# A change to a kernel

A Trainium2 kernel in raw Bass. Each change is traced through the code before it is run; then its result is given, and at the end why.

## The inputs

From the reference program:

~~~python
D_MODEL = 1024
BATCH = 1
SEQ = 512
DEPTH = 2
GRID_W = 64
CTX_LEN = 256
N_MIXERS = 2
N_A_LAYERS = (DEPTH + 1) // 2
N_B_LAYERS = DEPTH // 2
CHUNK = 64
EPS = 1e-6
N_MOD = 6
A_HEADS = 8
A_DK = D_MODEL // 16
A_DV = D_MODEL // 8
A_PROJ = 2 * A_HEADS * A_DK + 2 * A_HEADS * A_DV + 4 * A_HEADS
CONV_W = 5
B_HEADS = 8
B_DK = D_MODEL // B_HEADS
B_DV = D_MODEL // B_HEADS
B_PROJ = 2 * B_HEADS * B_DK + 2 * B_HEADS * B_DV
ROPE_BASE = 10000.0
N_EXPERTS = 16
EXPERT_FF = D_MODEL
CAPACITY_FACTOR = 2
DEPTH_2 = 1
MIX_WIDTH = D_MODEL
DA_HEADS = 4
DA_QK_DIM = 64
DA_V_DIM = 2 * DA_QK_DIM
DA_WIDTH = DA_HEADS * DA_V_DIM
GLA_HEADS = 4
GLA_V_DIM = 64
GLA_K_DIM = GLA_V_DIM // 2
GLA_WIDTH = GLA_HEADS * GLA_V_DIM
GLA_GATE_RANK = 16
GLA_GATE_NORM = 16.0
GLA_CHUNK = 64
POOL_WINDOWS = (2, 4, 8, 16)
POOL_GROUPS = 4
POOL_WIDTH = MIX_WIDTH - DA_WIDTH - GLA_WIDTH
POOL_GROUP_DIM = POOL_WIDTH // POOL_GROUPS
DA_Q_COLS = DA_HEADS * 2 * DA_QK_DIM
DA_V_COLS = DA_WIDTH
def setup_inputs(seed=0):
    out = dict(first_inputs(seed))
    for name, value in second_inputs(seed + 1).items():
        if name != "x":
            out[name + "_2"] = value
    return out
def setup_inputs(seed=0):
    import zlib
    import numpy as np
    out = dict(_drawn_inputs(seed))
    spreads = {}
    factors = {'norm_mix_g': 4.553,
     'norm_ffn_g': 4.888,
     'mlstm_conv_b': 8.0,
     'mlstm_igate_b': 8.0,
     'mlstm_head_norm_g': 5.833,
     'ret_group_norm_g': 8.0,
     'lambda_vecs_2': 5.166,
     'gla_gate_b_2': 5.596}
    for name, (base, spread) in spreads.items():
        noise = np.random.default_rng([zlib.crc32(name.encode()), seed]).standard_normal(out[name].shape)
        drawn = base * np.exp(spread * noise) if base else spread * noise
        out[name] = jnp.asarray(drawn.astype(out[name].dtype))
    for name, factor in factors.items():
        out[name] = (out[name] * factor).astype(out[name].dtype)
    return out
~~~

## The kernel

This version passes the check below. Parts that the changes do not touch are left out, as marked.

~~~python
from contextlib import ExitStack
import numpy as np
import concourse.bass as bass
from concourse import mybir
F32 = mybir.dt.float32
U32 = mybir.dt.uint32
ACT = mybir.ActivationFunctionType
ALU = mybir.AluOpType
AX_X = mybir.AxisListType.X
P = 128
D = 1024
KT = D // P
LAT, CTX = 512, 256
TOK = LAT + CTX
LT, CT = LAT // P, CTX // P
TT = LT + CT
# ... lines 17 to 19 left out
HEADS = 8
A_DK, DV = 64, 128
# ... lines 22 to 65 left out
    def __init__(self, eng, sem, at=0):
        self.eng, self.sem, self.at = eng, sem, at
# ... lines 68 to 83 left out
        self.ones = sb("ones", [P, P])
    def col(self, name, n=0):
        return self.vec[:, VEC_AT[name] + n, :]
    def cols(self, name, n):
        at = VEC_AT[name]
        return self.vec[:, at:at + n, 0]
def square_sums(ctx, nc, K, name, parts, ready, sq=None, pairs=False):
    if sq is None:
        sq = ctx.enter_context(nc.sbuf_tensor(f"{name}_sq", [P, 2, TOK], F32))
    def squares(act, sig, c=None):
# ... lines 94 to 104 left out
        step = Steps(pool, sig["sq_summed"])
# ... lines 106 to 116 left out
        self.first = [0]
# ... lines 118 to 121 left out
        self.sig = Signals(nc, name)
        self.landed = [self.sig[f"landed_{s}"] for s in range(self.SLOTS)]
        self.at = 0
# ... lines 125 to 133 left out
    def fill(self, sp, free, limit=None):
# ... lines 135 to 148 left out
class Modulations:
    def __init__(self, nc, ctx, K, dram, sig, name, parts):
        sb = lambda n, s: ctx.enter_context(nc.sbuf_tensor(f"{name}_{n}", s, F32))
        pb = lambda n, s: ctx.enter_context(nc.psum_tensor(f"{name}_{n}", s, F32))
        self.K, self.dram, self.sig, self.parts = K, dram, sig, parts
        self.w = sb("ada_w", [P, KT, D])
        self.row = sb("ada_row", [P, D // 4])
        self.ps, self.ps_t = pb("ada_ps", [P, 512]), pb("ada_pst", [P, 512])
    def products(self, pe, n, landed):
        sig = self.sig
# ... lines 159 to 173 left out
        sig, K = self.sig, self.K
# ... lines 175 to 177 left out
        at = VEC_AT["ada_b"] + layer * 48 + part * KT
        bias = K.vec[:, at:at + KT, 0].rearrange("p (c b) -> p c b", b=2)
# ... lines 180 to 193 left out
    def __init__(self, nc, ctx, K, dram, sig, name, parts, room=None, blocks=None):
        sb = lambda n, s: ctx.enter_context(nc.sbuf_tensor(f"{name}_{n}", s, F32))
        self.K, self.dram, self.sig, self.parts = K, dram, sig, parts
        self.w = (sb("ada_w", [P, 2, D])[:] if room is None else room).rearrange("p q (c n) -> p q c n", c=4) \
            if blocks is None else blocks
        self.row = sb("ada_row", [P, D // 4])
        self.bank = bank = ctx.enter_context(nc.psum_tensor(f"{name}_ada_ps", [P, 512], F32))
# ... lines 201 to 208 left out
        sig = self.sig
# ... lines 210 to 219 left out
    def turn(self, pe, n):
        pe.wait_ge(self.sig["ada_row"], n + 1)
        for b in range(2):
            mm = pe.transpose(self.ps_t[:, b * P:(b + 1) * P], self.row[:, b * P:(b + 1) * P], self.K.ident[:])
        mm.then_inc(self.sig["ada_turned"], 1)
# ... lines 225 to 230 left out
        self.K, self.dram, self.sig, self.rooms = K, dram, Signals(nc, "late"), (sixth, last)
# ... lines 232 to 238 left out
        self.row, self.ps, self.ps_t = row, bank[:, 0:256], bank[:, 256:512]
    def tensor(self, pe):
        sig = self.sig
# ... lines 242 to 254 left out
        dve.tensor_copy(self.row[:], self.ps).then_inc(self.sig["row"], 1)
    def finish(self, dve):
        K = self.K
        dve.wait_ge(self.sig["turned"], 1)
        turned = self.ps_t.rearrange("p (b c r) -> p c b r", b=2, c=4)
        bias = K.cols("ada_b", KT).rearrange("p (c b) -> p c b", b=2)
# ... lines 261 to 263 left out
def first_stage(nc, K, dram, prefetch):
    sig = Signals(nc, "first")
    with ExitStack() as ctx:
# ... lines 267 to 269 left out
        root = K.total[:, 0:TT, 0]
        halves = ((0, KT // 2), (KT // 2, KT))
        with nc.Block() as block:
# ... lines 273 to 300 left out
            def _(pe):
                pe.wait_ge(sig["ones"], 1)
                for k in range(KT):
                    pe.wait_ge(sig["squared"], k + 1)
                    rows = slice(32 * (k % 4), 32 * (k % 4) + 32)
                    for a, b in BOTH:
                        mm = pe.matmul(ps_q[rows, a:b], K.ones[:, 0:32], K.h[:, k, a:b], start=(k < 4), stop=(k >= 4),
                                       skip_group_check=True)
# ... lines 309 to 324 left out
def dense(nc, K, dram, name, feed, rhs, segments, evacuate, by_token=0, engine="vector", beside=None, limit=None, between=None):
# ... lines 326 to 328 left out
    sig = Signals(nc, name)
# ... lines 330 to 401 left out
def seven(nc, K, dram, name, feed, rhs, sums, evacuate, make=True, by_token=False, mods=(), room=None, on_scalar=None,
# ... lines 403 to 408 left out
    per = half // P if by_token else 1
    items = [(g, t) for g in range(groups) for t in range(per)]
    N = width if by_token else half
    sig = Signals(nc, name)
# ... lines 413 to 428 left out
    with ExitStack() as ctx:
        S = ctx.enter_context(nc.sbuf_tensor(f"{name}_s", [P, 2, 3, hk, width], F32))
        keep = ctx.enter_context(nc.sbuf_tensor(f"{name}_keep", [P, 4, N], F32))
        first, fifth, U, V = (keep[:, n] for n in range(4))
        ps = ctx.enter_context(nc.psum_tensor(f"{name}_ps", [P, 7, 512], F32))
        side = SideModulations(nc, ctx, K, dram, sig, name, mods, room) if mods else None
        bank = lambda c, n: ps[:, 6 if n == 3 else 3 * (c % 2) + n, 0:N]
# ... lines 436 to 439 left out
        with nc.Block() as block:
# ... lines 441 to 460 left out
            def _(pe):
# ... lines 462 to 465 left out
                for c, (g, t) in enumerate(items):
# ... lines 467 to 470 left out
                    for at, p in enumerate(order(c)):
# ... lines 472 to 503 left out
                        for k in range(hk):
# ... lines 505 to 507 left out
                            mm = pe.matmul(bank(c, b), lhs, mov, start=(begin and k == 0), stop=(k == hk - 1),
                                           skip_group_check=True)
# ... lines 510 to 607 left out
def silu_behind(out, width):
    def first(act, n, a, b, psum):
# ... lines 610 to 622 left out
class Norm:
    def __init__(self, K, segments, gain, shift, given=False, late=None):
        self.K, self.segments, self.gain, self.shift, self.given, self.late = K, segments, gain, shift, given, late
        self.tiles = segments[-1][1] // P
    def begin(self, nc, ctx, sig, name, ps, columns):
        self.sig, self.ps, self.columns = sig, ps, columns
        sb = lambda n, s: ctx.enter_context(nc.sbuf_tensor(f"{name}_{n}", s, F32))
        self.root = sb("norm_root", [P, TT])
# ... lines 631 to 634 left out
        K, sig = self.K, self.sig
# ... lines 636 to 645 left out
    def scalar(self, act, meanwhile=None):
        K, sig = self.K, self.sig
        if not self.given:
            act.wait_ge(sig["norm_summed"], 1)
            act.activation(self.root[:, 0:self.tiles], self.columns[:, 0:self.tiles], ACT.Sqrt, bias=K.col("eps"),
                           scale=1.0 / D).then_inc(sig["norm_root"], 1)
# ... lines 652 to 661 left out
    def vector(self, dve):
        K, sig, n = self.K, self.sig, self.tiles
        inverse = K.total[:, 0:n, 0]
        if not self.given:
            inverse = self.root[:, 0:n]
# ... lines 667 to 681 left out
class DoubleNorm:
    def __init__(self, K, once):
        self.K, self.once = K, once
    def begin(self, nc, ctx, sig, name, ps, columns):
        self.sig, self.ps = sig, ps
# ... lines 687 to 696 left out
    def scalar(self, act):
        K, sig = self.K, self.sig
        act.wait_ge(sig["norm_mean"], 1)
        act.activation(self.s[:], self.mean[:], ACT.Sqrt, bias=K.col("eps"), scale=1.0 / D).then_inc(sig["norm_root"], 1)
        act.wait_ge(sig["norm_spread"], 2)
        act.activation(self.once[:], self.ps[:, LAT:2 * LAT], ACT.Copy).then_inc(sig["once"], 1)
    def vector(self, dve):
        K, sig = self.K, self.sig
        step = Steps(dve, sig["norm_dve"])
        r = K.total[:, 0:LT, 0]
        spread = lambda col: (K.ident[:].unsqueeze(1).to_broadcast([P, LT, P]), col.unsqueeze(2).to_broadcast([P, LT, P]))
# ... lines 708 to 713 left out
        dve.tensor_tensor(self.diag[:, 0], *spread(self.s[:]), ALU.mult).then_inc(sig["norm_diag"], 1)
        dve.tensor_tensor(self.diag[:, 1], *spread(r), ALU.mult).then_inc(sig["norm_diag"], 1)
        dve.wait_ge(sig["norm_spread"], 1)
        for k in range(KT):
            dve.scalar_tensor_tensor(K.h[:, k, 0:LAT], K.x[:, k, 0:LAT], self.gains[:, k, :], self.ps[:, 0:LAT],
                                     ALU.mult, ALU.mult).then_inc(sig["normed"], 1)
        dve.wait_ge(sig["once"], 1)
def modulated_norm(K, layer, part, segments, given=False, late=None):
# ... lines 722 to 724 left out
    squares, sums = square_sums(ctx, nc, K, name, [(k, 0, width) for k in range(KT)],
                                lambda eng, sig, u: eng.wait_ge(sig["c12" if u % 2 == 0 else "c21"], u // 2 + 1), pairs=True)
    return {"scalar": squares, "gpsimd": sums}
def add_gated(K, layer, part):
    def evacuate(dve, step, n, a, b, psum, extra):
        cuts = [a] + [LAT] * (a < LAT < b) + [b]
        for a0, b0 in zip(cuts, cuts[1:]):
            gate = K.mod[:, layer, int(a0 >= LAT), (3 * part + 2) * KT + n, :]
# ... lines 733 to 738 left out
def log_sigmoid_on_vector(dve, steps, sig, key, z, y, s, t, out, scale=1.0):
    steps(dve.scalar_tensor_tensor(y, z, -1.0, z, ALU.mult, ALU.max))
    dve.sem_inc(sig[key + "_abs"], 1)
# ... lines 742 to 752 left out
def log_sigmoid_on_scalar(act, sig, key, y):
    act.wait_ge(sig[key + "_abs"], 1)
    act.activation(y, y, ACT.Exp, scale=-1.0).then_inc(sig[key + "_exp"], 1)
def route(nc, K, dram, layer, nt, streams, router, router_landed, ids, norm, prefetch):
    name = f"route{layer}"
    T = nt * P
    sig = Signals(nc, name)
    with ExitStack() as ctx:
# ... lines 761 to 773 left out
        table = sb("table", [P, 1])
        pb = lambda n, s: ctx.enter_context(nc.psum_tensor(f"{name}_{n}", s, F32))
# ... lines 776 to 884 left out
def experts_stage(nc, K, dram, layer, segments):
    nt = LT if len(segments) == 1 else TT
    both = nt == TT
# ... lines 888 to 904 left out
    with ExitStack() as ctx:
# ... lines 906 to 911 left out
        sig = Signals(nc, name)
# ... lines 913 to 923 left out
        with ExitStack() as sub:
            sbs = lambda n, s: sub.enter_context(nc.sbuf_tensor(f"{name}_{n}", s, F32))
# ... lines 926 to 933 left out
            sq = ring[:, 0:2].rearrange("p s m d -> p (s m d)").rearrange("p (n t) -> p n t", t=LAT)
            table = sbs("table", [P, 1])
# ... lines 936 to 966 left out
            with nc.Block() as block:
# ... lines 968 to 996 left out
                def _(pe):
                    def add_alone(e, batch):
# ... lines 999 to 1001 left out
                        if both:
                            for u in batch:
                                r, dt = units[u]
                                t0, t1, _, _ = streams[r]
                                for tt in range(t0, t1):
                                    pe.matmul(ps[:, room(u), (tt - t0) * P:(tt - t0 + 1) * P],
                                              acc_tok[:, tt, dt * P:(dt + 1) * P], K.ident[:], start=(tt == t0), stop=False,
                                              skip_group_check=True)
# ... lines 1010 to 1022 left out
                    def add_last(batch):
                        for u in batch:
                            if u >= BANKS:
                                pe.wait_ge(sig["summed"], u - BANKS + 1)
                        spread_result(batch, last_y, LAST % 2, bank, True, "turned")
                    def token_sums(batch):
                        for u in batch:
                            r, dt = units[u]
                            t0, t1, _, _ = streams[r]
                            pe.wait_ge(sig["squared"], u + 1)
                            for q in range(t1 - t0):
                                mm = pe.matmul(ps[32 * q:32 * q + 32, 7, r * P:(r + 1) * P], weigh[:, dt],
                                               sq[:, u % 8, q * P:(q + 1) * P], start=(u == 0), stop=(dt == KT - 1),
                                               skip_group_check=True)
# ... lines 1037 to 1084 left out
                def _(act):
                    def gate(e):
                        act.wait_ge(sig["w_used"], used_up(e, GATE))
                        if e >= 1:
                            act.wait_ge(sig["hid"], e)
                        ins = act.activation(silu[:, 0:2].rearrange("p g c -> p (g c)"), lat_ps(GATE), ACT.Silu)
                        if both:
                            ins = act.activation(silu[:, 2], ctx_ps(GATE), ACT.Silu)
                        ins.then_inc(sig["silu"], 1)
# ... lines 1094 to 1106 left out
                    for u, (r, dt) in enumerate(units):
                        t0, t1, _, _ = streams[r]
                        act.wait_ge(sig["summed"], u + 1)
                        if u >= 8:
                            act.wait_ge(sig["sq_summed"], u - 7)
                        act.activation(sq[:, u % 8, 0:span(u)], K.x[:, dt, t0 * P:t1 * P], ACT.Square).then_inc(sig["squared"], 1)
# ... lines 1113 to 1120 left out
                    act.activation(K.total[:, 0:nt, 0], sums_by_token[:, :, 0], ACT.Sqrt, bias=K.col("eps"),
                                   scale=1.0 / D).then_inc(sig["root"], 1)
                @block.vector
                def _(dve):
# ... lines 1125 to 1198 left out
                    for u in range(len(units)):
# ... lines 1200 to 1202 left out
                        add(u, bank(u)).then_inc(sig["summed"], 1)
                    dve.wait_ge(sig["root"], 1)
# ... lines 1205 to 1214 left out
def mlstm_gates(nc, ctx, K, dram, w, landed, gate_rows, gate_tok, v, chunks):
# ... lines 1216 to 1233 left out
    def turn(pe, sig):
        pe.wait_ge(sig["m_exp"], 1)
        for n, u, rows in ((0, 0, gate_rows[:, 0]), (0, 1, gate_rows[:, 2]), (1, 0, weights[:, 1])):
            for tt in range(TT):
                mm = pe.transpose(turned[n][:, u * TT + tt], rows[:, tt * P:(tt + 1) * P], K.ident[0:R, 0:R])
        mm.then_inc(sig["turned"], 1)
# ... lines 1240 to 1246 left out
    def chain(dve, sig):
        step = Steps(dve, sig["dve"])
# ... lines 1249 to 1253 left out
        for kind, (t, bias) in enumerate(((ig, "ig_b"), (fg, "fg_b"))):
# ... lines 1255 to 1281 left out
        dve.sem_inc(sig["rows"], 1)
# ... lines 1283 to 1319 left out
    sig = chunks["sig"]
# ... lines 1321 to 1325 left out
def mlstm_attention(nc, K, dram, qk, v, o, gate_room, gate_tok, room, chunks):
    sig, E, W, decay = (chunks[n] for n in ("sig", "E", "W", "decay"))
# ... lines 1328 to 1331 left out
    with ExitStack() as ctx:
# ... lines 1333 to 1338 left out
        pb = lambda n, s: ctx.enter_context(nc.psum_tensor(f"mlstm_{n}", s, F32))
        ps_s, ps_o, ps_u = pb("pss", [P, 1024]), pb("pso", [P, 4, 512]), pb("psu", [P, 2, 512])
# ... lines 1341 to 1352 left out
        with nc.Block() as block:
# ... lines 1354 to 1370 left out
            def _(pe):
# ... lines 1372 to 1403 left out
                def outs(h, q):
# ... lines 1405 to 1407 left out
                    if n >= 2:
                        pe.wait_ge(sig["normed"], n - 1)
# ... lines 1410 to 1417 left out
                    for b in range(2):
                        t = 2 * q + b
                        for d in range(2):
                            if place[d][t]:
                                mm = pe.matmul(out(n)[:, b, d], W[p % 2][half(h), d, tile(t)],
                                               state[half(h), p % 2, d, place[d][t] - 1], start=False, stop=True,
                                               skip_group_check=True)
# ... lines 1425 to 1450 left out
            def _(act):
                def exps(h, d, tiles):
                    act.wait_ge(sig["masked"], h + 1)
                    for t in tiles:
                        ins = act.activation(E[:, h % 4, d, tile(t)], E[:, h % 4, d, tile(t)], ACT.Exp,
                                             bias=gate_tok[:, t, 32 * d + h:32 * d + h + 1])
                    if d == 1 and t == TT - 1:
                        ins.then_inc(sig["exped"], 1)
                def first(h, q):
# ... lines 1460 to 1463 left out
                    ins.then_inc(sig["first"], 1)
                def squares(h, tiles):
                    act.wait_ge(sig["normed"], unit(h, 3))
                    for t in tiles:
                        if h:
                            act.wait_ge(sig["squared"], TT * (h - 1) + t + 1)
                        act.activation(K.sumsq[:, tile(t)], y[:, h, t], ACT.Square, accum_out=ss[:, h, t:t + 1]
                                       ).then_inc(sig["squared"], 1)
                def root(p):
                    act.wait_ge(sig["squared"], TT * (2 * p + 2))
                    act.activation(ss[:, 2 * p:2 * p + 2], ss[:, 2 * p:2 * p + 2], ACT.Sqrt, bias=K.col("eps"),
                                   scale=1.0 / DV).then_inc(sig["root"], 1)
# ... lines 1476 to 1500 left out
            def _(dve):
                step = Steps(dve, sig["dve"])
                def weigh(h):
# ... lines 1504 to 1510 left out
                    dve.sem_inc(sig["used"], 1)
                def scale_k(p):
# ... lines 1513 to 1521 left out
                    dve.sem_inc(sig["used"], 1)
# ... lines 1523 to 1544 left out
                def invert(h, q):
# ... lines 1546 to 1551 left out
                    dve.reciprocal(rv, rv).then_inc(sig["r"], 1)
                def second(h, q):
                    n = unit(h, q)
                    dve.wait_ge(sig["r"], n + 1)
                    dve.wait_ge(sig["first"], n + 1)
# ... lines 1557 to 1559 left out
                    ins.then_inc(sig["normed"], 1)
                def scale_y(h):
                    if h % 2 == 0:
                        dve.wait_ge(sig["root"], h // 2 + 1)
                        dve.reciprocal(ss[:, h:h + 2], ss[:, h:h + 2]).then_inc(sig["inverted"], 1)
# ... lines 1565 to 1567 left out
                def gate(h):
                    dve.wait_ge(sig["filled"], turn_of[f"y{h}"] + 1)
                    dve.scalar_tensor_tensor(o[:, h], ps_s[:, 0:TOK], K.col("head_norm_g", h), o[:, h], ALU.mult,
                                             ALU.mult).then_inc(sig["used"], 1)
# ... lines 1572 to 1610 left out
def mlstm_layer(nc, K, dram):
    with ExitStack() as ctx:
# ... lines 1613 to 1624 left out
        with ExitStack() as sub:
            sbs = lambda n, s: sub.enter_context(nc.sbuf_tensor(f"mlstm_{n}", s, F32))
# ... lines 1627 to 1629 left out
            def evacuate_o(act, sig, n, ps, done):
                act.activation(o[:, n], ps[:, 0:TOK], ACT.Sigmoid).then_inc(done, 1)
# ... lines 1632 to 1638 left out
        halves = four_sums((K.h[:].rearrange("p k t -> p (k t)"), 4, TOK // 2))
        seven(nc, K, dram, "mout", feed, o, halves, add_gated(K, 0, 0), mods=[(1, 0), (1, 1)],
              beside=sums_beside(ctx, nc, K, "mout", TOK))
        feed.release()
def mlstm_projections(nc, K, dram, feed, qk, v, o, gate_room, gate_w, gate_w_landed):
    with ExitStack() as ctx:
# ... lines 1645 to 1651 left out
        with ExitStack() as early:
            CTX_AT, WIDE = LAT + 4, TOK + 2
            halves = four_sums((o[:].rearrange("p k t -> p (k t)"), 4, TOK // 2))
# ... lines 1655 to 1690 left out
            def silu(act, sig, c, before=1):
                if c >= before:
                    act.wait_ge(sig["conv"], PER_PAIR * (c + 1 - before))
                    for n in (2 * c - 2, 2 * c - 1):
                        act.activation(qk[:, n, 0:TOK], qk[:, n, 0:TOK], ACT.Silu, bias=K.col("conv_b", n))
# ... lines 1696 to 1705 left out
            def evacuate_v(dve, step, tt, c, psum, extra):
                by_head = lambda t: None if t is None else t.rearrange("p (h c) -> p h c", h=2)
                return plus(dve, v[:, tt, 2 * c:2 * c + 2, 0:DV], by_head(psum), by_head(extra))
# ... lines 1709 to 1713 left out
class Rope:
    def __init__(self, nc, ctx, dram, v):
        sb = lambda n, s: ctx.enter_context(nc.sbuf_tensor(f"rope_{n}", s, F32))
        self.dram = dram
# ... lines 1718 to 1725 left out
    def turn(self, dve, sig, x, u):
        step = Steps(dve, sig["rope"], 3 * u)
        wide = lambda t: t[:].unsqueeze(1).to_broadcast([P, 4, LAT])
        xv = x[:, 4 * u:4 * u + 4, 0:LAT]
        dve.wait_ge(sig[f"swapped_{u}"], 64)
        step(dve.tensor_tensor(self.swapped[:, u], self.swapped[:, u], wide(self.sin), ALU.mult))
        step(dve.tensor_tensor(xv, xv, wide(self.cos), ALU.mult))
        step(dve.tensor_tensor(xv, xv, self.swapped[:, u], ALU.add))
# ... lines 1734 to 1739 left out
    def turn_k(self, k):
        def work(dve, sig, c):
            if c in (1, 2):
                dve.wait_ge(sig["rope_tables"], 32)
                self.turn(dve, sig, k, c - 1)
        return work
    def load_q(self, q):
        def work(pool, sig):
            self.swap(pool, sig, q)
            pool.wait_ge(sig["means"], 1)
            for tt in range(TT):
                pool.tensor_tensor(self.by_head[:, tt], self.by_head[:, tt],
                                   self.mean[:, tt].unsqueeze(2).to_broadcast([P, HEADS, DV]), ALU.subtract)
        return work
    def turn_q(self, q):
        def work(dve, sig, c):
            if c == 0:
                dve.tensor_reduce(self.mean[:], self.by_head, AX_X, ALU.add).then_inc(sig["added"], 1)
                dve.wait_ge(sig["added"], 1)
                dve.tensor_scalar(self.mean[:], self.mean[:], 1.0 / DV, None, ALU.mult).then_inc(sig["means"], 1)
            elif c < 3:
                self.turn(dve, sig, q, c - 1)
        return work
def retention_layer(nc, K, dram):
    SCALE = DV ** -0.5
    NL, NC = 7 * P, 5 * P
    with ExitStack() as ctx:
# ... lines 1767 to 1769 left out
        k = sb("k", [P, HEADS, TOK])
# ... lines 1771 to 1774 left out
        halves = four_sums((flat(q), 2, TOK // 2), (flat(g), 2, TOK // 2))
# ... lines 1776 to 1781 left out
        with ExitStack() as sub:
            rope = Rope(nc, sub, dram, v)
            seven(nc, K, dram, "rq", feed, latents, tails(K), add_into(q), after=rope.turn_k(k),
                  beside={"gpsimd": rope.load_k(k)})
            first, others = silu_behind(g, LAT)
            seven(nc, K, dram, "rg", feed, latents, tails(K), add_into(g), make=False, on_scalar=first, after=rope.turn_q(q),
                  beside={"gpsimd": rope.load_q(q), "scalar": others}, limit=feed.first[4] + 2)
        sig = Signals(nc, "ret")
        with ExitStack() as sub:
            sbs = lambda n, s: sub.enter_context(nc.sbuf_tensor(f"reta_{n}", s, F32))
            idle = feed.slots[:, 2:4].rearrange("p s n -> p (s n)")
            tables, at = [], 0
            for width in (NL, NL, NL, NC, NC):
                tables.append(idle[:, at:at + width])
                at += width
            later, sooner, once, ctx_f, ctx_b = tables
            logg, la, lb, lc = (sbs(n, [P, 16]) for n in ("logg", "la", "lb", "lc"))
# ... lines 1799 to 1805 stand in the diff
            side = SideModulations(nc, sub, K, dram, sig, "ret", [(1, 2), (1, 3), (1, 4), (1, 5)],
                                   blocks=K.x[:, :, LAT:TOK].rearrange("p (q c) n -> p q c n", q=2))
            with nc.Block() as block:
                @block.sync
# ... lines 1810 to 1815 stand in the diff
                def _(pe):
                    def mix(h):
                        pe.wait_ge(sig["weighted"], TT * (h + 1))
                        if h >= 2:
                            pe.wait_ge(sig["copied"], h - 1)
                        for j in range(TT):
# ... lines 1822 to 1837 stand in the diff
                                pe.wait_ge(sig["weighted"], u - 3)
# ... lines 1839 to 1851 stand in the diff
                    act.wait_ge(sig["tables"], 80)
# ... lines 1853 to 1866 stand in the diff
                        act.activation(lat_w[:], later, ACT.Copy, scale=logg[:, h:h + 1]).then_inc(sig["lat_later"], 1)
                        act.wait_ge(sig["lat_log"], h + 1)
                        act.activation(lat_w[:], lat_w[:], ACT.Exp).then_inc(sig["lat_exp"], 1)
# ... lines 1870 to 1882 stand in the diff
                    log_sigmoid_on_vector(dve, step, sig, "g", K.cols("decay_logit", 16), la[:], lb[:], lc[:], logg[:])
                    dve.sem_inc(sig["logg"], 1)
                    dve.wait_ge(sig["tables"], 80)
                    def gate(h):
                        dve.wait_ge(sig["squared"], h + 1)
                        step(dve.scalar_tensor_tensor(y[:, h], ps_y[:, h % 2], K.col("ret_gn_g", h), g[:, h], ALU.mult,
# ... lines 1889 to 1898 stand in the diff
                                                      ALU.mult, ALU.add))
                        dve.sem_inc(sig["lat_log"], 1)
                        dve.wait_ge(sig["lat_exp"], h + 1)
                        step(dve.tensor_tensor(lat_w[:], lat_w[:], once, ALU.mult))
                        dve.wait_ge(sig["ctx_exp"], h + 1)
                        step(dve.tensor_tensor(ctx_w[:], ctx_w[:], ctx_x[:], ALU.add))
                        if h >= 2:
                            dve.wait_ge(sig["mixed"], h - 1)
                        for j in range(TT):
                            dve.wait_ge(sig["scores"], h * TT + j + 1)
                            w = lat_w[:, (3 - j) * P:(3 - j) * P + LAT] if j < LT else ctx_w[:, (5 - j) * P:(5 - j) * P + LAT]
                            dve.scalar_tensor_tensor(prob[:, h % 2, j], ps_s[:, (h * TT + j) % 4], SCALE, w, ALU.mult,
                                                     ALU.mult).then_inc(sig["weighted"], 1)
# ... lines 1912 to 1927 stand in the diff
        feed.release()
def hybrid_tables(nc, ctx, dram, mixed):
    sb = lambda n, s: ctx.enter_context(nc.sbuf_tensor(f"hyt_{n}", s, F32))
    NB = 5 * P
    T = {"w_lr": sb("w_lr", [P, KT, 32]), "gla_gate_w": sb("gate_w", [P, P]), "keep": sb("keep", [P, LAT]),
         "causal": sb("causal", [P, P]), "heads": sb("heads", [P, GLA_HEADS * GLA_DV]), "reverse": sb("reverse", [P, P]),
         "spread": sb("spread", [P, 4, 32]), "back": sb("back", [P, 3, P]), "rel_bias": sb("rel", [32, DA_HEADS])}
    T["pool_w"] = sb("pool_w", [P, 2, P])
    flat = mixed[:].rearrange("p k t -> p (k t)")
    T["bucket"], T["never"], T["by_dist"] = flat[0:32, 0:NB], flat[0:DA_HEADS, NB:2 * NB], flat[0:DA_HEADS, 2 * NB:3 * NB]
    T["slanted"] = mixed[:, 4:8]
    def load(pool, sig):
        for n in ("w_lr", "bucket", "rel_bias", "never", "gla_gate_w", "spread", "back", "reverse", "keep", "causal", "heads"):
            dst = T[n] if n in ("bucket", "never") else T[n][:]
            pool.dma_start(dst, dram[n]).then_inc(sig["tables"], 16)
        pool.memset(T["pool_w"][:], 0.0).then_inc(sig["pool_clear"], 1)
        pool.wait_ge(sig["pool_clear"], 1)
        for g in range(4):
            rows = slice(64 * (g % 2), 64 * (g % 2) + 64)
# ... lines 1947 to 1950 left out
def hybrid_mixers(nc, K, dram, feed, f, v, mixed, T, sig):
    H, C, PAD = DA_HEADS, GLA_CHUNK, 16
# ... lines 1953 to 1955 left out
    with ExitStack() as ctx:
        sb = lambda n, s: ctx.enter_context(nc.sbuf_tensor(f"hym_{n}", s, F32))
        bias = sb("bias", [P, H, LAT])
        s, wt, diag = sb("s", [P, 3, 2, LAT]), sb("wt", [P, 2, LT, P]), sb("diag", [P, 2, 2, P])
        top, total, inverse = sb("top", [P, 2, 2]), sb("total", [P, 2, 2]), sb("inverse", [P, 2, 2])
        lam, lam2, prod, minus = sb("lam", [P, 2]), sb("lam2", [P, 1]), sb("prod", [P, 2, DA_QK]), sb("minus", [P, P])
        gain, rq, root = sb("gain", [P, 1]), sb("rq", [P, 4 * H, 2]), sb("root", [P, LAT])
# ... lines 1963 to 1971 left out
        share = K.h[:, 0:4, LAT:TOK]
        halves = lambda t: t.rearrange("p (a n) -> p a n", a=2)
        head_sq = lambda h: K.x[:, 2 * h:2 * h + 2, LAT:TOK]
        gla_sq = (to_end, b)
        qk_sq = lambda u: s[:, u // 2, u % 2] if u < 6 else bias[:, u - 6]
        by_chunk = lambda t: t[:].rearrange("p (n c) -> p n c", c=C)
        group = lambda h: slice(32 * h, 32 * h + 32)
        with nc.Block() as block:
            @block.sync
            def _(sp):
# ... lines 1982 to 1988 left out
                for c in range(3):
                    if feed.asked < feed.first[-1]:
# ... lines 1991 to 1993 left out
            def _(pe):
# ... lines 1995 to 2005 left out
                def spread_k(h):
                    if h >= 2:
                        pe.wait_ge(sig["k_scaled"], h - 1)
                    pe.matmul(ps[:, 2 + h % 2], T["back"][group(h), 2], root[group(h)], start=True,
                              stop=True).then_inc(sig["k_spread"], 1)
                def reverse_bias(h):
                    pe.wait_ge(sig[f"slanted_{h}"], 16)
                    if h >= 2:
                        pe.wait_ge(sig["bias"], h - 1)
                    pe.matmul(ps[:, 4 + h % 2], T["reverse"][:], T["slanted"][:, h], start=True,
                              stop=True).then_inc(sig["reversed"], 1)
                def scores(u):
# ... lines 2018 to 2020 left out
                    for m in range(2):
                        rows = slice(DA_QK * m, DA_QK * (m + 1))
                        pe.matmul(ps[:, 2 + 2 * (u % 2) + m, 0:(i + 1) * P], f[rows, h, i * P:(i + 1) * P],
                                  f[rows, H + h, 0:(i + 1) * P], start=True, stop=True).then_inc(sig["scores"], 1)
                def turn(u):
                    h, i = units[u]
                    pe.wait_ge(sig["diag"], 2 * (u + 1))
                    if u >= 1:
                        pe.wait_ge(sig["turned_out"], u)
                    for j in range(i + 1):
                        for m in range(2):
                            mm = pe.matmul(ps[:, 6, j * P:(j + 1) * P], s[:, u % 3, m, j * P:(j + 1) * P], diag[:, u % 2, m],
                                           start=(m == 0), stop=(m == 1))
                    mm.then_inc(sig["turned"], 1)
                def mix(u):
                    h, i = units[u]
                    pe.wait_ge(sig["turned_out"], u + 1)
                    pe.wait_ge(sig["v"], LT * (h // 2 + 1))
                    if u % LT == 0 and h >= 1:
                        pe.wait_ge(sig["out"], h)
                    to = ps[:, 7, i * P:(i + 1) * P] if u < NUM - 1 else ps[:, 2, 0:P]
                    for j in range(i + 1):
                        mm = pe.matmul(to, v[:, j, h * P:(h + 1) * P], wt[:, u % 2, j], start=(j == 0), stop=(j == i))
                    mm.then_inc(sig["mixed"], 1)
# ... lines 2045 to 2050 left out
                def linear_scores(h):
# ... lines 2052 to 2055 left out
                    rows = slice(GLA_DK * h, GLA_DK * (h + 1))
# ... lines 2057 to 2060 left out
                def outer(n):
# ... lines 2062 to 2065 left out
                    rows = slice(C * (n % 2), C * (n % 2 + 1))
# ... lines 2067 to 2075 left out
                def linear_mix(pair):
# ... lines 2077 to 2079 left out
                    for t in range(LT):
                        for n in (2 * t, 2 * t + 1):
                            pe.matmul(to[:, n * C:(n + 1) * C], state(n)[:, pair * P:(pair + 1) * P],
                                      q_dec[:, n * C:(n + 1) * C], start=(n % 2 == 0), stop=False, skip_group_check=True)
                        for h in (2 * pair, 2 * pair + 1):
                            rows = slice(GLA_DV * (h % 2), GLA_DV * (h % 2 + 1))
                            mm = pe.matmul(to[rows, t * P:(t + 1) * P], v[:, t, H * P + h * GLA_DV:H * P + (h + 1) * GLA_DV],
                                           att[:, h, t * P:(t + 1) * P], start=False, stop=True, skip_group_check=True)
                    mm.then_inc(sig["linear_mixed"], 1)
                def sum_first():
                    pe.wait_ge(sig["head_squared"], H - 1)
                    pe.wait_ge(sig["linear_squared"], 2)
                    for h in range(H - 1):
                        mm = pe.matmul(ps[group(h), 1], T["spread"][:, 2], head_sq(h), start=True, stop=(h == 2),
                                       skip_group_check=True)
                    for n in range(2):
                        mm = pe.matmul(ps[group(n), 1], T["spread"][:, 3], gla_sq[n][:], start=False, stop=True,
                                       skip_group_check=True)
# ... lines 2098 to 2105 left out
                def sum_last(part):
                    pe.wait_ge(sig["head_squared"], H + part)
                    a, e = ((P, LAT), (0, P))[part]
                    sq = head_sq(H - 1)
                    for c in range(2):
                        a0, e0 = max(a, 256 * c), min(e, 256 * c + 256)
                        if a0 < e0:
                            mm = pe.matmul(ps[group(H - 1), (3, 5)[part], a0:e0], T["spread"][:, 2],
                                           sq[:, c, a0 - 256 * c:e0 - 256 * c], start=(c == a // 256), stop=True,
                                           skip_group_check=True)
                    mm.then_inc(sig["last_summed"], 1)
                def spread_last(part):
                    pe.wait_ge(sig["last_inverse"], part + 1)
                    a, e = ((P, LAT), (0, P))[part]
                    pe.matmul(ps[:, (4, 6)[part], a:e], T["back"][group(H - 1), 0], last_root[group(H - 1), a:e], start=True,
                              stop=True).then_inc(sig["last_spread"], 1)
# ... lines 2122 to 2131 left out
                for u in range(2 * H):
                    h = u % H
                    pe.wait_ge(sig["qk_squared"], u + 1)
                    mm = pe.matmul(ps[group(h), 6], T["spread"][:, u // H], qk_sq(u), start=(u < H), stop=(u >= H),
                                   skip_group_check=True)
# ... lines 2137 to 2156 left out
                pe.wait_ge(sig["bias"], H)
# ... lines 2158 to 2205 left out
            def _(act):
# ... lines 2207 to 2211 left out
                def keep_bias(h):
                    act.wait_ge(sig["reversed"], h + 1)
                    act.activation(bias[:, h], ps[:, 4 + h % 2], ACT.Copy).then_inc(sig["bias"], 1)
                def make_diag(u):
                    act.wait_ge(sig["inverse"], u + 1)
                    for m in range(2):
                        act.activation(diag[:, u % 2, m], (K.ident, minus)[m][:], ACT.Copy,
                                       scale=inverse[:, u % 2, m:m + 1]).then_inc(sig["diag"], 1)
# ... lines 2220 to 2233 left out
                def keep_head(h):
# ... lines 2235 to 2237 left out
                    act.activation(head_sq(h), halves(mixed[:, h]), ACT.Square).then_inc(sig["head_squared"], 1)
# ... lines 2239 to 2249 left out
                def keep_pool(t):
                    act.wait_ge(sig["pool_product"], t + 1)
                    act.activation(mixed[:, 6 + t], ps[:, (t + 1) % 2], ACT.Copy,
                                   scale=K.col("pool_scale", t)).then_inc(sig["pool_out"], 1)
                def keep_linear(pair):
# ... lines 2255 to 2257 left out
                    act.activation(gla_sq[pair][:], mixed[:, 4 + pair], ACT.Square).then_inc(sig["linear_squared"], 1)
                for u in range(2 * H):
                    act.activation(qk_sq(u), f[:, u], ACT.Square).then_inc(sig["qk_squared"], 1)
# ... lines 2261 to 2263 left out
                act.activation(root[:], ps[:, 6], ACT.Sqrt, bias=K.col("eps")).then_inc(sig["qk_root"], 1)
                keep_v(1)
                act.wait_ge(sig["z_abs"], 1)
                act.activation(ya[:], ya[:], ACT.Exp, scale=-1.0).then_inc(sig["z_exp"], 1)
# ... lines 2268 to 2275 left out
                for u in range(NUM):
# ... lines 2277 to 2302 left out
                    if u == 14:
                        act.wait_ge(sig["first_summed"], 1)
                        act.activation(root[0:96], ps[0:96, 1], ACT.Sqrt, bias=K.col("eps")[0:96]).then_inc(sig["first_root"], 1)
# ... lines 2306 to 2309 left out
                for part, (a, e) in enumerate(((P, LAT), (0, P))):
                    act.wait_ge(sig["last_summed"], part + 1)
                    act.activation(last_root[group(H - 1), a:e], ps[group(H - 1), (3, 5)[part], a:e], ACT.Sqrt,
                                   bias=K.col("eps")[group(H - 1)]).then_inc(sig["last_root"], 1)
            @block.vector
            def _(dve):
# ... lines 2316 to 2362 left out
                dve.tensor_tensor(gain[:], K.col("q_norm_g"), K.col("k_norm_g"), ALU.mult).then_inc(sig["gain"], 1)
                dve.tensor_scalar(K.col("subln_g"), K.col("subln_g"), 1.0 - LAM_INIT, None, ALU.mult).then_inc(sig["gain"], 1)
# ... lines 2365 to 2373 left out
                dve.reciprocal(root[:], root[:]).then_inc(sig["qk_inverse"], 1)
# ... lines 2375 to 2386 left out
                dve.wait_ge(sig["bias"], H)
                for u, (h, i) in enumerate(units):
# ... lines 2389 to 2391 left out
                    for m in range(2):
                        dve.wait_ge(sig["scores"], 2 * u + m + 1)
                        dve.scalar_tensor_tensor(s[:, u % 3, m, 0:n], ps[:, 2 + 2 * (u % 2) + m, 0:n], rq[:, i * H + h, m:m + 1],
                                                 bias[:, h, n0:n0 + n], ALU.mult, ALU.add).then_inc(sig["biased"], 1)
                    if u >= 1:
                        dve.wait_ge(sig["exp"], 2 * u)
                        dve.reciprocal(inverse[:, (u - 1) % 2], total[:, (u - 1) % 2]).then_inc(sig["inverse"], 1)
# ... lines 2399 to 2421 left out
                    elif u == 10:
                        grow(7)
                        dve.sem_inc(sig["states"], 1)
# ... lines 2425 to 2431 left out
                dve.reciprocal(inverse[:, (NUM - 1) % 2], total[:, (NUM - 1) % 2]).then_inc(sig["inverse"], 1)
                dve.wait_ge(sig["first_root"], 1)
                dve.reciprocal(root[0:96], root[0:96]).then_inc(sig["first_inverse"], 1)
# ... lines 2435 to 2437 left out
                for part, (a, e) in enumerate(((P, LAT), (0, P))):
                    dve.wait_ge(sig["last_root"], part + 1)
                    r = last_root[group(H - 1), a:e]
                    dve.reciprocal(r, r).then_inc(sig["last_inverse"], 1)
                scale_first(3)
                scale_first(4)
                for part, (a, e) in enumerate(((P, LAT), (0, P))):
                    dve.wait_ge(sig["last_spread"], part + 1)
# ... lines 2446 to 2448 left out
            def _(pool):
# ... lines 2450 to 2469 left out
                pool.sem_inc(sig["pooled"], 1)
        feed.done()
def hybrid_block(nc, K, dram, out):
# ... lines 2473 to 2484 left out
        sig = Signals(nc, "hym")
# ... lines 2486 to 2497 left out
    with ExitStack() as ctx:
        feed = Feed(nc, ctx, "feed_f", [(dram["ffn_gate"], KT, CHUNK_COLS), (dram["ffn_up"], KT, CHUNK_COLS),
                                        (dram["ffn_down"], FT, P)])
        ff = ctx.enter_context(nc.sbuf_tensor("ff", [P, FT, LAT], F32))
        product = ctx.enter_context(nc.sbuf_tensor("ff_product", [P, 4, LAT // 2], F32))
        first, others = silu_behind(ff, LAT)
# ... lines 2504 to 2529 left out
        K = Kept(nc, ctx)
# ... lines 2531 to 2536 left out
def constants():
# ... lines 2538 to 2573 left out
    spread = np.zeros((P, 4, 32), f)
    back = np.zeros((P, 3, P), f)
    spread[p, 0, upper] = spread[p, 1, 2 + upper] = spread[p, 3, 1 + upper] = 1.0 / 64
# ... lines 2577 to 2596 left out
    two = lambda v: np.concatenate([v.reshape(64, 1)] * 2, 0)
# ... lines 2598 to 2646 left out
def kernel(**inputs):
# ... lines 2648 to 2651 left out
    dram = {n: nc.dram_tensor(f"in_{n}", v.shape, F32, kind="ExternalInput").ap() for n, v in arrays.items()}
    for layer in range(DEPTH):
        for n in ("h_rows", "acc") if layer == 0 else ("h_rows",):
            dram[f"{n}{layer}"] = nc.dram_tensor(f"{n}{layer}", (4 * (TOK if layer == 0 else LAT), D // 4), F32).ap()
# ... lines 2656 to 2663 left out
~~~

## The check

Each version is built for the chip and then run in the instruction-level simulator with its race detector on. The run must end, and the outputs must be finite and agree with the reference within bounds. A version can fail by a data race, a semaphore race, a deadlock, NaN or inf, wrong values, a read of memory that it has not written, or a refusal by the build. The simulator fills memory that was never written with NaN and refuses most reads of bytes that still belong to an earlier tile. The race detector takes semaphore waits and drains, with what follows from them, as order. Queue order serves between TensorE's matmuls and transposes, except in the row-tile case below; on another engine it does not order a compute instruction's write after an earlier compute instruction's read, whatever the distance. It also counts as data races, when nothing orders them, two engines on one PSUM bank and 32-partition quadrant, reads included; two matmuls from different row tiles of one tiling mode into one bank and quadrant; and two Pool instructions in which different Q7 cores both read or both write the same 16 partitions, the cores being counted from each operand's start partition. A wait on an engine's compute instruction covers its earlier compute instructions. Most reads of SBUF or PSUM bytes last written under another tensor's name are refused, padding included.

## Change 1, to the kernel above

~~~diff
--- before.py
+++ after.py
@@ -1799,7 +1799,10 @@
             lat_w, ctx_w = sbs("lat_w", [P, NL]), sbs("ctx_w", [P, NC])
             ctx_x = sbs("ctx_x", [P, NC])
             prob = sbs("prob", [P, 2, TT, LAT])
-            sq, rstd = sbs("sq", [P, LAT]), sbs("rstd", [P, LAT])
+            rstd = sbs("rstd", [P, LAT])
+            sq = lambda h: K.h[:, 2 * (h % 4):2 * (h % 4) + 2, LAT:TOK]
+            means, back, table = sbs("means", [P, 4, 32]), sbs("back", [P, 3, P]), sbs("table", [P, 1])
+            group = lambda h: slice(32 * (h % 4), 32 * (h % 4) + 32)
             ps_s = sub.enter_context(nc.psum_tensor("ret_pss", [P, 4, 512], F32))
             ps_y = sub.enter_context(nc.psum_tensor("ret_psy", [P, 2, 512], F32))
             ps_n = sub.enter_context(nc.psum_tensor("ret_psn", [P, 512], F32))
@@ -1810,6 +1813,8 @@
                 def _(sp):
                     for t, n in ((later, "later"), (sooner, "sooner"), (once, "once"), (ctx_f, "ctx_f"), (ctx_b, "ctx_b")):
                         sp.dma_start(t, dram[n]).then_inc(sig["tables"], 16)
+                    for t, n in ((means, "spread"), (back, "back")):
+                        sp.dma_start(t[:], dram[n]).then_inc(sig["norm_tables"], 16)
                     for m in range(2 * HEADS):
                         side.load(sp, m)
                 @block.tensor
@@ -1822,16 +1827,24 @@
                             mm = pe.matmul(ps_y[:, h % 2], v[:, j, h * DV:(h + 1) * DV], prob[:, h % 2, j],
                                            start=(j == 0), stop=(j == TT - 1))
                         mm.then_inc(sig["mixed"], 1)
-                    def sum_squares(h):
-                        pe.wait_ge(sig["squared"], h + 1)
+                    def sum_squares(first):
+                        pe.wait_ge(sig["norm_tables"], 32)
+                        pe.wait_ge(sig["squared"], first + 4)
+                        if first:
+                            pe.wait_ge(sig["normed"], 4)
+                        for h in range(4):
+                            mm = pe.matmul(ps_n[group(h)], means[:, 2], sq(h), start=True, stop=True, skip_group_check=True)
+                        mm.then_inc(sig["summed"], 1)
+                    def spread(h):
+                        pe.wait_ge(sig["inverse"], 1)
                         if h >= 1:
-                            pe.wait_ge(sig["root"], h)
-                        pe.matmul(ps_n[:], K.ones[:], sq[:], start=True, stop=True).then_inc(sig["summed"], 1)
+                            pe.wait_ge(sig["normed"], h)
+                        pe.matmul(ps_n[:], back[group(h), 0], rstd[group(h)], start=True, stop=True).then_inc(sig["spread"], 1)
                     for h in range(HEADS):
-                        if h >= 2:
-                            if h % 2 == 0:
-                                side.turn(pe, h // 2 - 1)
-                            sum_squares(h - 2)
+                        if h >= 2 and h % 2 == 0:
+                            side.turn(pe, h // 2 - 1)
+                        if h == 5:
+                            sum_squares(0)
                         for j in range(TT):
                             u = h * TT + j
                             if u >= 4:
@@ -1839,13 +1852,19 @@
                             pe.matmul(ps_s[:, u % 4], k[:, h, j * P:(j + 1) * P], q[:, h], start=True,
                                       stop=True).then_inc(sig["scores"], 1)
                         side.piece(pe, 2 * h)
+                        if h >= 6:
+                            spread(2 * h - 12)
                         if h >= 1:
                             mix(h - 1)
+                        if h >= 6:
+                            spread(2 * h - 11)
                         side.piece(pe, 2 * h + 1)
-                    sum_squares(HEADS - 2)
+                    mix(HEADS - 1)
                     side.turn(pe, HEADS // 2 - 1)
-                    mix(HEADS - 1)
-                    sum_squares(HEADS - 1)
+                    sum_squares(4)
+                    pe.wait_ge(sig["inverse"], 2)
+                    for h in range(4):
+                        pe.matmul(ps_s[:, h], back[group(h), 0], rstd[group(h)], start=True, stop=True).then_inc(sig["spread"], 1)
                 @block.scalar
                 def _(act):
                     log_sigmoid_on_scalar(act, sig, "g", la[:])
@@ -1853,14 +1872,12 @@
                     act.wait_ge(sig["logg"], 1)
                     def square(h):
                         act.wait_ge(sig["mixed"], h + 1)
-                        if h >= 1:
-                            act.wait_ge(sig["summed"], h)
-                        act.activation(sq[:], ps_y[:, h % 2], ACT.Square).then_inc(sig["squared"], 1)
-                    def root(h):
-                        act.wait_ge(sig["summed"], h + 1)
-                        if h >= 1:
-                            act.wait_ge(sig["normed"], h)
-                        act.activation(rstd[:], ps_n[:], ACT.Sqrt, bias=K.col("eps"), scale=1.0 / DV).then_inc(sig["root"], 1)
+                        if h >= 4:
+                            act.wait_ge(sig["summed"], 1)
+                        act.activation(sq(h), ps_y[:, h % 2].rearrange("p (a n) -> p a n", a=2), ACT.Square).then_inc(sig["squared"], 1)
+                    def root(n):
+                        act.wait_ge(sig["summed"], n + 1)
+                        act.activation(rstd[:], ps_n[:], ACT.Sqrt, bias=K.col("eps")).then_inc(sig["root"], 1)
                     for h in range(HEADS):
                         if h >= 1:
                             act.wait_ge(sig["weighted"], TT * h)
@@ -1870,13 +1887,13 @@
                         act.activation(ctx_w[:], ctx_f, ACT.Exp, scale=logg[:, h:h + 1])
                         act.activation(ctx_x[:], ctx_b, ACT.Exp,
                                        scale=logg[:, HEADS + h:HEADS + h + 1]).then_inc(sig["ctx_exp"], 1)
-                        if h >= 2:
-                            root(h - 2)
+                        if h == 5:
+                            root(0)
                         if h >= 1:
                             square(h - 1)
-                    root(HEADS - 2)
+                    act.activation(table[:], K.col("eps"), ACT.Sqrt)
                     square(HEADS - 1)
-                    root(HEADS - 1)
+                    root(1)
                 @block.vector
                 def _(dve):
                     step = Steps(dve, sig["dve"])
@@ -1889,10 +1906,8 @@
                                                       ALU.mult))
                         dve.sem_inc(sig["copied"], 1)
                     def normalise(h):
-                        dve.wait_ge(sig["root"], h + 1)
-                        step(dve.reciprocal(rstd[:], rstd[:]))
-                        step(dve.tensor_tensor(y[:, h], y[:, h], rstd[:], ALU.mult))
-                        dve.sem_inc(sig["normed"], 1)
+                        dve.wait_ge(sig["spread"], h + 1)
+                        dve.tensor_tensor(y[:, h], y[:, h], ps_n[:], ALU.mult).then_inc(sig["normed"], 1)
                     for h in range(HEADS):
                         dve.wait_ge(sig["lat_later"], h + 1)
                         step(dve.scalar_tensor_tensor(lat_w[:], sooner, logg[:, HEADS + h:HEADS + h + 1], lat_w[:],
@@ -1912,16 +1927,24 @@
                             if j == 2 and h >= 2 and h % 2 == 0:
                                 side.finish(dve, h // 2 - 1)
                         dve.wait_ge(sig["weighted"], TT * (h + 1))
-                        if h >= 2:
-                            normalise(h - 2)
+                        if h >= 6:
+                            normalise(2 * h - 12)
                         if h >= 1:
                             gate(h - 1)
+                        if h == 5:
+                            dve.wait_ge(sig["root"], 1)
+                            dve.reciprocal(rstd[:], rstd[:]).then_inc(sig["inverse"], 1)
+                        if h >= 6:
+                            normalise(2 * h - 11)
                         if h % 2:
                             side.keep_row(dve, h // 2)
+                    gate(HEADS - 1)
                     side.finish(dve, HEADS // 2 - 1)
-                    normalise(HEADS - 2)
-                    gate(HEADS - 1)
-                    normalise(HEADS - 1)
+                    dve.wait_ge(sig["root"], 2)
+                    dve.reciprocal(rstd[:], rstd[:]).then_inc(sig["inverse"], 1)
+                    for h in range(4):
+                        dve.wait_ge(sig["spread"], h + 5)
+                        dve.tensor_tensor(y[:, 4 + h], y[:, 4 + h], ps_s[:, h], ALU.mult)
         sig.release()
         seven(nc, K, dram, "rout", feed, y, four_sums((flat(k), 4, LAT // 2)), add_gated(K, 1, 0),
               beside=sums_beside(ctx, nc, K, "rout", LAT))
~~~

### Trace

1. Hunks in order.
- Buffers: `sq` becomes a view `K.h[:, 2*(h%4):2*(h%4)+2, LAT:TOK]`; new SBUF `means` [P,4,32], `back` [P,3,P], `table` [P,1]; `group(h)` is partitions 32*(h%4) to +32.
- SP: two DMAs on `norm_tables`.
- PE: `sum_squares(first)` sums four heads into quadrants of `ps_n`; `spread(h)` writes all of `ps_n`; the tail issues four matmuls into `ps_s[:, 0..3]`.
- ACT: `square` waits `summed` ≥ 1 for h ≥ 4; `root(n)` runs twice, without scale and without the `normed` wait; a Sqrt into `table`.
- DVE: `normalise` multiplies by `ps_n`; two reciprocals on `inverse`; the tail multiplies by `ps_s[:, h]`.

2. New names. `means` and `back` are DMA-written, 2 × 16 = 32. `sum_squares` waits `norm_tables` ≥ 32 on PE, ahead of every `spread`. `dram["spread"]` and `dram["back"]` are already loaded by `hybrid_tables` with shapes [P,4,32] and [P,3,P]. `sq(h)` is written and read under the name `K.h`; h%4 = 3 gives k 6:8, inside KT = 8. Its 2 × 256 columns match the rearranged `ps_y[:, h % 2]`. SBUF: 2048 B removed, 512 + 1536 + 4 added. No PSUM is added.

3. Values. The Sqrt lost `scale=1.0 / DV`, so `means[:, 2]` must carry 1/128, and `back[group, 0]` must select the matching row. The lines that fill `spread[:, 2]` and `back[:, 0]` are left out. `sum_first` and `spread_last` pair the same two slices for heads of width DA_V_DIM = 128, equal to DV. Unused rows give sqrt(eps), finite after the reciprocal. All four quadrants × 512 columns of `ps_n` are written before `root` reads them.

4. Accumulation. Each `ps_n[group(h)]` matmul has `start=True, stop=True` and K = 128, so these are column tiles on different quadrants. The Trainium skill, PSUM — Partial Sum Buffer, states that a first matmul clears bits only on the quadrants it writes, and that column tiles may share a bank. Nothing accumulates here.

5. First group, cycle check. PE at h=5 waits `squared` ≥ 4. ACT `square(3)` sits at its h=4 and needs `mixed` ≥ 4, from `mix(3)` at PE h=4, which is earlier. ACT h=5: `root(0)` waits `summed` ≥ 1, then `square(4)` waits `mixed` ≥ 5 and `summed` ≥ 1. That `summed` wait orders the overwrite of `sq(0)` after PE's read. DVE h=5: `gate(4)` needs `squared` ≥ 5; the reciprocal needs `root` ≥ 1. PE `mix(4)` needs `weighted` ≥ 30, given by DVE h=4, and `copied` ≥ 3, given by DVE h=3. No cycle.

6. Spreads at h=6 and 7. PE issues spread(0), mix(5), spread(1), then spread(2), mix(6), spread(3). DVE issues normalise(0), gate(5), [no reciprocal], normalise(1), then normalise(2), gate(6), normalise(3).
- `spread(0)` waits `inverse` ≥ 1, which follows `root` ≥ 1, so ACT's read of `ps_n` is finished.
- `spread(1)` waits `normed` ≥ 1. `normalise(0)` comes after `weighted` 42, which needs scores up to 42, issued before spread(0).
- `spread(2)` waits `normed` ≥ 2; normalise(1) follows gate(5), which needs `squared` 6, `mixed` 6, issued before spread(1).
- `spread(3)` waits `normed` ≥ 3.
Each write to `ps_n` is after the previous DVE read, and each read waits `spread` ≥ h+1. `y[:, h]` comes from `gate`, a `step`, whose body is left out.

7. Do the spreads race across row tiles in `ps_n`? `back[group(h), 0]` has K = 32 from partition 32h, so each h is a different row tile writing one bank. The chain `spread` → normalise → `normed` → next spread puts a semaphore between each pair. Against `sum_squares`: `inverse` ≥ 1 before spread(0), and `normed` ≥ 4 before `sum_squares(4)`. Closed.

8. Second group. `sum_squares(4)` waits `squared` ≥ 8 and `normed` ≥ 4. `square(7)` needs `mixed` ≥ 8 from `mix(7)`, now issued first. `mix(7)` needs `weighted` 48 and `copied` ≥ 6 (gate(5)). `normed` 4 comes at DVE h=7, with no dependence on the tail. No cycle.

9. The `normed` wait left `root`. Does `root(1)` overwrite `rstd` while a spread still reads it? It waits `summed` ≥ 2, raised by the last matmul of `sum_squares(4)`. That covers the earlier PE instructions, spread(3) included, and it follows `normed` ≥ 4 as well. The first reciprocal is ordered through `inverse` ≥ 1. Closed by `act.wait_ge(sig["summed"], n + 1)`.

10. Tail matmuls into `ps_s[:, h]`. These are row tiles 0 to 3, back to back with no wait, but `ps_s` is [P,4,512] fp32, so each index is its own 2 KiB bank. No bank is shared between row tiles. Are the last score readers done? Units 44 to 47 use banks 0 to 3; `mix(7)` waited `weighted` ≥ 48 earlier on PE, and `inverse` ≥ 2 covers them again. DVE reads bank h after `spread` ≥ h+5 while PE writes bank h+1, a different bank. `spread` has one incrementing engine and counts 1 to 8 in order; the Trainium skill, TensorE: Matmul & The Clock Gate, states that matmuls complete in program order.

11. `y[:, 4+h]` in the tail. `gate(7)` is a `step` followed by `sem_inc(copied)`. The read of `y[:, 7]` comes after `root` ≥ 2 and `spread` ≥ 8. `step(...)` then `dve.sem_inc(copied)` signals that `gate` is complete only if `Steps` waits after each instruction; the lines are left out. The final multiplies carry no increment; the reader `seven("rout")` is in a later block, and the block-exit ordering is not printed.

12. `ps_y` between engines. ACT `square(h)` reads the bank; `gate(h)` waits `squared` ≥ h+1; `mix(h+2)` waits `copied` ≥ h+1. Ordered.

13. `table`. One write, no reader. It reads `K.col("eps")`, a [P,1] operand, with no bias; the other stages keep a `table` tile of the same shape, with their uses left out. Same-engine neighbours touch other bytes.

14. Does `K.h[..., LAT:TOK]` hold live data? Earlier stages read `K.h` in finished blocks. Inside this block `SideModulations` uses `K.x[:, :, LAT:TOK]`, not `K.h`. `rout` takes `y` and `flat(k)`. Where `y` and `v` live is left out. `tails(K)` belongs to `rq` and `rg`, both finished.

15. Semaphore values. `summed` reaches 1, then 2, with `squared` ≥ 8 needed before the second, so the waits ≥ 1 in `square` are met by the first increment. `pe.wait_ge(inverse, 1)` precedes the second increment through `root` ≥ 2. `normed` ends at 4, and 4 is its highest wait.

16. Weighing. No printed line leaves an access unordered, and no cycle appears. The riskiest new access is the rewrite of `rstd` by `root(1)`, closed by its `summed` ≥ 2 wait behind `pe.wait_ge(sig["normed"], 4)`. Next come the unwaited row-tile matmuls in the tail, closed by separate banks. The remaining risk is in unprinted constants and placement. The forecast is a pass.

Verdict before the run: it passes the check (chance of passing: 82 in 100).

### Result

The version passed the check.

## Why change 1 passed

A near version failed with a data race:

~~~text
PsumBankConflict: PSUM bank conflict (core 0): PE WRITE(ret_pss) and the earlier PE WRITE(ret_pss) both use PSUM bank 0, partitions 0-31, and nothing orders them: the earlier instruction is PE instruction #6873 and engine PE is only synchronized with PE instructions through #6872. PSUM collision: two Tensor Engine matmuls from different row tiles (stationary operands at SBUF partitions 0 and 32, tiling mode 32x128) write the same PSUM bank quadrant (partitions 0-127 and 0-127) without ordering. The PE array runs different row tiles of one tiling mode concurrently; on trn2 this is NRT error 1004 (PSUM_COLLISION) at 4 or more fp32 columns per matmul and silently wrong sums at 1-2 columns.
[cut]
~~~

From that version to this one (the hunks that bear on the fault; one other is left out):

~~~diff
--- before.py
+++ after.py
@@ -1804,6 +1804,4 @@
             means, back, table = sbs("means", [P, 4, 32]), sbs("back", [P, 3, P]), sbs("table", [P, 1])
             group = lambda h: slice(32 * (h % 4), 32 * (h % 4) + 32)
-            HALVES = ((0, LAT // 2), (LAT // 2, LAT))
-            last_spread = lambda n, h: ps_s[:, 2 * n + h // 2, (h % 2) * (LAT // 2):(h % 2 + 1) * (LAT // 2)]
             ps_s = sub.enter_context(nc.psum_tensor("ret_pss", [P, 4, 512], F32))
             ps_y = sub.enter_context(nc.psum_tensor("ret_psy", [P, 2, 512], F32))
@@ -1865,9 +1863,7 @@
                     side.turn(pe, HEADS // 2 - 1)
                     sum_squares(4)
-                    for n, (a, b) in enumerate(HALVES):
-                        pe.wait_ge(sig["inverse"], 2 + n)
-                        for h in range(4):
-                            pe.matmul(last_spread(n, h), back[group(h), 0], rstd[group(h), a:b], start=(h % 2 == 0), stop=True,
-                                      skip_group_check=True).then_inc(sig["spread"], 1)
+                    pe.wait_ge(sig["inverse"], 2)
+                    for h in range(4):
+                        pe.matmul(ps_s[:, h], back[group(h), 0], rstd[group(h)], start=True, stop=True).then_inc(sig["spread"], 1)
                 @block.scalar
                 def _(act):
~~~

The weakest place is the tail on PE, four matmuls issued with no wait between them: `pe.matmul(ps_s[:, h], back[group(h), 0], rstd[group(h)], ...)`. Each stationary operand has 32 partitions starting at 0, 32, 64 or 96, so each is a different row tile. The Trainium skill, PSUM — Partial Sum Buffer, states the rule: different row tiles may not access one PSUM bank at the same time, and software must order them. The index `h` keeps it right: `ps_s` is `[P, 4, 512]` fp32, 2048 bytes per index, so each row tile has its own bank. The four `spread(h)` matmuls do share `ps_n`, and there `pe.wait_ge(sig["normed"], h)` orders each after the one before.

The near version wrote to `last_spread(n, h)`, bank `2 * n + h // 2`. For n = 0, h = 0 and h = 1 both land in bank 0, columns 0:256 and 256:512, after a single wait on `inverse`. The message names that case: `ret_pss`, bank 0, stationary operands at partitions 0 and 32, the earlier write being PE instruction #6873 while PE is synchronized with its own instructions only through #6872. The instruction #6873 is likely the h = 0 matmul. Disjoint columns give no protection; message and skill page agree. Neither version's behaviour on a chip is shown: not run.

The trace in hindsight. Step 10 decided it: the unwaited row-tile matmuls each own a bank of `ps_s`. Step 7 closed the same hazard on `ps_n`.

Step 2 says "SBUF: 2048 B removed, 512 + 1536 + 4 added"; the sum is 2052 and holds. Step 16 ranks the tail second, and the near version's failure lies there. 

Steps 3, 11 and 14 rested on left-out lines: the contents of `spread[:, 2]` and `back[:, 0]`, the body of `Steps` and the block exit, and whether `K.h[..., LAT:TOK]` was free. The pass settles these for the simulator only.

To carry over. When matmuls with 32-partition stationary operands from different start partitions are issued back to back, compute the PSUM bank of each output. Two of one tiling mode in one bank and quadrant need a semaphore wait or an explicit drain between them, even on disjoint columns.
